# A change to a kernel

A Trainium2 kernel in Tile for eight cores. Each change is traced through the code before it is run; then its result is given, and at the end why.

## The inputs

From the reference program:

~~~python
D_MODEL = 1024
BATCH = 1
SEQ = 512
DEPTH = 2
CHUNK = 64
EPS = 1e-6
HEAD_DIM = 64
H_A = D_MODEL // (2 * HEAD_DIM)
A_PREV_CHUNKS = 8
MAX_REL_DIST = 256
H_B = D_MODEL // (2 * HEAD_DIM)
H_B_KV = H_B // 4
B_WINDOW = 128
B_PREV_CHUNKS = B_WINDOW // CHUNK
ATTN_PROJ = 3 * H_A * HEAD_DIM + H_B * HEAD_DIM + 2 * H_B_KV * HEAD_DIM
D_INNER = 2 * D_MODEL
SSM_HEAD_DIM = 64
SSM_HEADS = D_INNER // SSM_HEAD_DIM
SSM_GROUPS = 4
SSM_STATE = 128
SSM_CONV = 4
SSD_CHUNK = 64
SSM_CONV_CH = D_INNER + 2 * SSM_GROUPS * SSM_STATE
SSM_PROJ = D_INNER + SSM_CONV_CH + SSM_HEADS
D_FF = ((8 * D_MODEL // 3 + 127) // 128) * 128
FFN_CONV = 3
kernel_name = "chunk_causal_hybrid_attn_ssd_convffn"
_drawn_inputs = setup_float32
def setup_float32(seed: int = 0) -> dict:
    key = jax.random.key(0)
    ks = jax.random.split(key, 24)
    n_even, n_odd = (DEPTH + 1) // 2, DEPTH // 2
    nrm = lambda k, shape, scale: jax.random.normal(k, shape, jnp.float32) * scale
    dt0 = jnp.exp(jax.random.uniform(ks[15], (n_odd, SSM_HEADS), jnp.float32,
                                     np.log(1e-3), np.log(1e-1)))
    return {
        "x": nrm(ks[0], (BATCH, SEQ, D_MODEL), 1.0),
        "norm_mix": 1.0 + nrm(ks[1], (DEPTH, D_MODEL), 0.05),
        "norm_ffn": 1.0 + nrm(ks[2], (DEPTH, D_MODEL), 0.05),
        "attn_w_in": nrm(ks[3], (n_even, D_MODEL, ATTN_PROJ), D_MODEL ** -0.5),
        "attn_w_out": nrm(ks[4], (n_even, (H_A + H_B) * HEAD_DIM, D_MODEL), ((H_A + H_B) * HEAD_DIM) ** -0.5),
        "relpos_table": nrm(ks[5], (n_even, H_A, 2 * MAX_REL_DIST + 1), 0.2),
        "q_norm_a": 1.0 + nrm(ks[6], (n_even, HEAD_DIM), 0.05),
        "k_norm_a": 1.0 + nrm(ks[7], (n_even, HEAD_DIM), 0.05),
        "q_norm_b": 1.0 + nrm(ks[8], (n_even, HEAD_DIM), 0.05),
        "k_norm_b": 1.0 + nrm(ks[9], (n_even, HEAD_DIM), 0.05),
        "sinks": nrm(ks[10], (n_even, H_B), 0.5),
        "ssm_w_in": nrm(ks[11], (n_odd, D_MODEL, SSM_PROJ), D_MODEL ** -0.5),
        "ssm_conv_w": nrm(ks[12], (n_odd, SSM_CONV, SSM_CONV_CH), SSM_CONV ** -0.5),
        "ssm_conv_b": nrm(ks[13], (n_odd, SSM_CONV_CH), 0.02),
        "ssm_dt_bias": dt0 + jnp.log(-jnp.expm1(-dt0)),
        "ssm_a_log": jnp.log(jax.random.uniform(ks[14], (n_odd, SSM_HEADS), jnp.float32, 1.0, 16.0)),
        "ssm_d": 1.0 + nrm(ks[16], (n_odd, SSM_HEADS), 0.1),
        "ssm_norm": 1.0 + nrm(ks[17], (n_odd, D_INNER), 0.05),
        "ssm_w_out": nrm(ks[18], (n_odd, D_INNER, D_MODEL), D_INNER ** -0.5),
        "ffn_w_in": nrm(ks[19], (DEPTH, D_MODEL, 2 * D_FF), D_MODEL ** -0.5),
        "ffn_conv_w": nrm(ks[20], (DEPTH, FFN_CONV, D_FF), FFN_CONV ** -0.5),
        "ffn_conv_b": nrm(ks[21], (DEPTH, D_FF), 0.02),
        "ffn_w_out": nrm(ks[22], (DEPTH, D_FF, D_MODEL), D_FF ** -0.5),
    }
def setup_float32(seed=0):
    import zlib
    import numpy as np
    out = dict(_drawn_inputs(seed))
    spreads = {}
    factors = {'q_norm_a': 8.0,
     'k_norm_a': 8.0,
     'q_norm_b': 5.695,
     'k_norm_b': 4.854,
     'sinks': 3.01,
     'ssm_conv_b': 2.855,
     'ffn_conv_b': 3.706,
     'relpos_table': 3.413}
    for name, (base, spread) in spreads.items():
        noise = np.random.default_rng([zlib.crc32(name.encode()), seed]).standard_normal(out[name].shape)
        drawn = base * np.exp(spread * noise) if base else spread * noise
        out[name] = __import__('jax').numpy.asarray(drawn.astype(out[name].dtype))
    for name, factor in factors.items():
        out[name] = (out[name] * factor).astype(out[name].dtype)
    return out
def setup_inputs():
    return {k: jnp.asarray(v).astype(jnp.bfloat16) for k, v in setup_float32(0).items()}
~~~

## The kernel

This version passes the check below. Parts that the changes do not touch are left out, as marked.

~~~python
import contextlib
import numpy as np
import ml_dtypes
from concourse import mybir
import concourse.bass as bass
AX = ("core_a", "core_b", "hbm")
F32 = mybir.dt.float32
FR_ = mybir.dt.float32r
BF = mybir.dt.bfloat16
AF = mybir.ActivationFunctionType
OP = mybir.AluOpType
NEG = -1.0e30
EPS = 1e-6
G8 = [list(range(8))]
S = 512
NB = 2
T = S // NB
NT = T // 128
# ... lines 19 to 31 left out
def _consts():
    bf = ml_dtypes.bfloat16
    ident = np.eye(128, dtype=np.float32)
# ... lines 35 to 52 left out
class Planner:
    def __init__(self):
        self.free = dict.fromkeys("PVAGD", 0.0)
        self.rdy, self.who, self.done, self.threads = {}, {}, set(), []
# ... lines 57 to 84 left out
    def spawn(self, gen, prio, lag=None):
        if lag is None:
            lag = self.lag
        if not isinstance(lag, tuple):
            lag = lag, 0.0
        th = [gen, prio, self.now, None, lag]
        self.lag, old = lag, self.lag
        th[3] = next(gen, None)
        self.lag = old
        if th[3] is not None:
            self.threads.append(th)
    def run(self):
        while self.threads:
# ... lines 98 to 105 left out
            lo = min(b[0] for b in best)
            _, s, th = min((b for b in best if b[0] <= lo + 0.03), key=lambda b: b[2][1])
# ... lines 108 to 116 left out
class Engine:
# ... lines 118 to 135 left out
    def _cost(self, name, writes, reads, func, extra):
# ... lines 137 to 142 left out
        if self._key == "A":
            table = {AF.Ln: "L", AF.Exp: "L", AF.Silu: "S"}.get(func, self._plan.table)
            load = 1.28 if table != self._plan.table else 0
            if load:
                self._eng.preload_act_table_set({"L": "natural_log_exp_and_others", "S": "silu_and_others"}[table])
# ... lines 148 to 161 left out
def kernel(tc, ins, outs):
    nc = tc.nc
    out = outs[0]
    SP = nc.sync
    plan = Planner()
    PE, V, A, GP = (Engine(plan, e, k) for e, k in ((nc.tensor, "P"), (nc.vector, "V"), (nc.scalar, "A"), (nc.gpsimd, "G")))
    spawn = plan.spawn
    pid = SP.partition_id()
# ... lines 170 to 180 left out
    with st:
        W = st.enter_context(tc.sbuf_pool(name="wts", bufs=1))
        ps = st.enter_context(tc.psum_pool(name="ps", bufs=8))
        wk = st.enter_context(tc.sbuf_pool(name="wk", bufs=2))
        ET = mybir.EngineType
        st.enter_context(tc.manual_schedule(engines={ET.PE, ET.Activation, ET.DVE}))
        def pt(shape, dt=F32, name="ps"):
            return ps.tile(shape, dt, tag="ps", name=name)
        def mm(o, l, r, start, stop, **kw):
            return PE.matmul(o, l, r, start=start, stop=stop, **kw)
        xin = wk.tile([128, 4, 1024], BF, name="xin", tag="big", bufs=3)
        xsrc = ins["x"][0].rearrange("(t p) d -> p t d", p=128)
        identt = W.tile([128, 128], BF, name="identt")
# ... lines 194 to 203 left out
        nc.scalar.dma_start(out=identt[:], in_=id_d[:, :])
# ... lines 205 to 213 left out
        snk = W.tile([1, 2], BF, name="snk")
        nc.gpsimd.dma_start(out=snk[:, 0:1], in_=ins["sinks"][0:1, 0:1])
        GP.tensor_copy(ext[:, 385:640], ext[:, 384:385].to_broadcast([1, 255]))
        nc.gpsimd.dma_start(out=ext_d[:].unsqueeze(0), in_=ext[:])
        slp = W.tile([1, 1], F32, name="slp")
        for t in range(2):
            SP.dma_start(out=xin[:, t, :], in_=xsrc[:, t, :])
        for j, off in enumerate([pid * 64, 1536 + pid * 64, 512 + pid * 64, 2048 + pid4 * 64, 1024 + pid * 64, 2176 + pid4 * 64]):
            SP.dma_start(out=wa[:, :, j * 64:(j + 1) * 64],
                         in_=awi[0, :, bass.ds(off, 64)].rearrange("(k p) c -> p k c", p=128))
        SP.dma_start(out=slp[:], in_=sl_d[bass.ds(pid, 1), :])
        SP.dma_start(out=cb[:], in_=cb_d[:, :])
# ... lines 226 to 232 stand in the diff
        zc = W.tile([128, 1], F32, name="zc")
        onesf = W.tile([1, 128], F32, name="onesf")
        epsc = W.tile([128, 1], F32, name="epsc")
        onec = W.tile([128, 1], F32, name="onec")
        mhalf = W.tile([128, 1], F32, name="mhalf")
        gbuf = W.tile([119, 3, S + 2], BF, name="gbuf")
        dgF = [W.tile([119, 3, 3, 118], BF, name=f"dgF{l}") for l in range(2)]
        xbuf = W.tile([128, 4, S + 3], BF, name="xbuf")
        for tl, v in ((zc, 0.0), (onesf, 1.0), (epsc, EPS), (onec, 1.0), (mhalf, -0.5), (FR, 0.0)):
            V.memset(tl[:], v)
        GP.memset(gbuf[96:119], 1.0)
        GP.memset(gbuf[0:118, :, 0:2], 0.0)
        for l in range(2):
            V.memset(dgF[l][96:119, :, 0, :], 0.0)
        V.memset(xbuf[:, :, 0:3], 0.0)
        onesr = W.tile([128, 128], FR_, name="onesr")
        GP.tensor_copy(onesr[:], bo[:, 128:256])
        GP.tensor_copy(qn[64:128, 0, :], zc[64:128].to_broadcast([64, S]))
        GP.tensor_copy(qn[0:64, 1, :], zc[0:64].to_broadcast([64, S]))
        for l in range(2):
            V.memset(wf[l][:, :, 704:736], 0.0)
        xo = W.tile([128, 4, 128], BF, name="xo")
        SP.dma_start(out=xo[:], in_=ins["x"][0, :, bass.ds(pid * 128, 128)].rearrange("(t p) d -> p t d", p=128))
# ... lines 256 to 261 stand in the diff
            SP.dma_start(out=wo[64 * h:64 * h + 64], in_=awo[0, 512 * h:512 * h + 512, :].rearrange("(r p) c -> p r c", p=64))
        slow = []
        def load(out_, in_, chain):
            d = SP.dma_start(out=out_, in_=in_)
            if chain:
                if len(slow) >= 2:
                    tc.add_manual_dep(d.ins, slow[-2], mybir.DependencyInfo(mybir.DependencyClass.Sync, mybir.DependencyReason.DATA), reason="few loads in flight")
                slow.append(d.ins.name)
        def load_ffn(l, kp, rp):
            for k0 in range(0, 8, kp):
                for j in range(2):
                    load(wf[l][:, k0:k0 + kp, j * 352:(j + 1) * 352],
                         fin_[l, k0 * 128:(k0 + kp) * 128, bass.ds(pid * 352 + j * 2816, 352)].rearrange("(k p) c -> p k c", p=128), l)
            src = fwo[l].rearrange("(r q) c -> r q c", r=8)
            for r0 in range(0, 8, rp):
                load(w2[l][:117, r0:r0 + rp], src[r0:r0 + rp, 0:351, :].rearrange("r (p m) c -> p r m c", m=3), l)
            load(w2[l][117:118, :, 0, :], src[:, 351:352, :].rearrange("r p c -> p r c"), l)
        SP.dma_start(out=PRc[0:1, :], in_=ins["norm_mix"][1:2, bass.ds(pid * 128, 128)])
# ... lines 280 to 282 left out
        for tap in range(4):
            SP.dma_start(out=PRb[2 * tap:2 * tap + 2, :], in_=cw[0, tap, bass.ds(pid * 256, 256)].rearrange("(j p) -> j p", p=128))
        SP.dma_start(out=PRb[8:12, :], in_=cw[0, :, bass.ds(2048 + pid2 * 128, 128)])
        SP.dma_start(out=PRb[12:16, :], in_=cw[0, :, bass.ds(2560 + pid2 * 128, 128)])
        SP.dma_start(out=PRb[16:18, :], in_=scb[0, bass.ds(pid * 256, 256)].rearrange("(j p) -> j p", p=128))
        SP.dma_start(out=PRb[18:19, :], in_=scb[0:1, bass.ds(2048 + pid2 * 128, 128)])
        SP.dma_start(out=PRb[19:20, :], in_=scb[0:1, bass.ds(2560 + pid2 * 128, 128)])
        for l in range(2):
            for m in range(3):
                n = 117 if m else 118
                SP.dma_start(out=dgF[l][118:119, m, 0, 0:n], in_=fcb[l:l + 1, m:m + 3 * n - 2:3])
# ... lines 294 to 302 left out
        for j, nm in enumerate(("ssm_dt_bias", "ssm_a_log", "ssm_d")):
# ... lines 304 to 308 left out
        ident, flip = identt[:], cb[:, 0:128]
        arel, maskb, triu, gtm = cb[:, 128:384], cb[:, 384:640], cb[:, 640:768], cb[:, 768:896]
        blk, ones = bo[:, 0:128], bo[:, 128:256]
        identf = cf[:, 0:128]
        def rsq(o_, i_, scale):
            A.activation(o_, i_, AF.Ln, bias=epsc[0:o_.shape[0]], scale=scale)
            A.activation(o_, o_, AF.Exp, scale=-0.5)
        wr = [wk.tile([128, 8, 128], FR_, name="wr", tag="gat", bufs=4) for _ in range(3)]
        xT = [wk.tile([128, 8, T], FR_, name="xT", tag="big", bufs=3) for _ in range(2)]
# ... lines 318 to 329 left out
        def transposes(t, pX, h):
            for k in range(4 * h, 4 * h + 4):
                PE.transpose(pX[:, k, :], xin[:, t, k * 128:(k + 1) * 128], ident)
        def evac(eng, t, pX, h):
            dst = xT[t // 2][:, 4 * h:4 * h + 4, t % 2 * 128:t % 2 * 128 + 128]
            src = pX[:, 4 * h:4 * h + 4, :]
            if eng is V:
                V.tensor_copy(dst, src)
            else:
                A.activation(dst, src, AF.Copy)
        def xsquares(t):
            junk = wk.tile([128, 1024], BF, name="junk", tag="f2", bufs=4)
            A.activation(junk[:], xin[:, t, :], AF.Square, accum_out=ssx[:, t:t + 1])
        def xcols(b):
            c = slice(b * NT, (b + 1) * NT)
            yield after("V", ssx)
            V.tensor_scalar(out=mcol[b][:], in0=ssx[:, c], scalar1=1.0 / 1024, scalar2=EPS, op0=OP.mult, op1=OP.add)
# ... lines 347 to 349 left out
            A.activation(rcol[b][:], rcol[b][:], AF.Exp, scale=-0.5)
            done.add(f"rc{b}")
        def at(t, *tiles):
            for tl in tiles:
                plan.rdy[tl[:].tensor.name] = t
                plan.who[tl[:].tensor.name] = "D"
        def foldw(j, h, a=False):
            if a:
                for k in range(4 * h, 4 * h + 4):
                    A.activation(wr[j][:, k, :], wa[:, k, j * 128:(j + 1) * 128], AF.Copy, scale=gT[:, k:k + 1])
                return
            V.tensor_tensor(out=wr[j][:, 4 * h:4 * h + 4], in0=wa[:, 4 * h:4 * h + 4, j * 128:(j + 1) * 128], in1=gT[:, 4 * h:4 * h + 4].unsqueeze(2).to_broadcast([128, 4, 128]), op=OP.mult)
        def filler(n):
            pw = pt([128, 128])
            for _ in range(n):
                mm(pw[:], ident, ident, True, True)
        def warm(n):
            pw = pt([128, 128])
            for _ in range(n):
                mm(pw[:], ident, ident, True, True)
        at(3.0, identt, PRa)
# ... lines 371 to 377 left out
        at(13.6, FR)
# ... lines 379 to 381 left out
        PE.transpose(pP[:], PRa[0:8, :], ident[0:8, 0:8])
        V.tensor_copy(gT[:], pP[:])
        warm(8)
        px = [pt([128, 8, 128], BF) for _ in range(2)]
# ... lines 386 to 398 left out
        xsquares(1)
        at(8.0, bk[0], qn, onesr)
        at(14.0, bk[1])
        at(18.0, wf[0])
        at(20.0, w2[0])
        at(40.0, ws)
        at(50.0, wso, wf[1], w2[1])
        x0 = W.tile([128, S], F32, name="x0")
        kn = W.tile([128, S], FR_, name="kn")
        vT = W.tile([128, 4, 128], BF, name="vT")
        xres1 = W.tile([128, S], F32, name="xres1")
        ss = W.tile([128, 3], F32, name="ss")
# ... lines 411 to 417 stand in the diff
        hb = W.tile([128, 3, 4], F32, name="hb")
        def prep_bias():
            pP2 = pt([128, 4])
            mm(pP2[:, 0:1], ones[0:1, :], snk[:, 0:1], True, True)
            mm(pP2[:, 1:2], onesf[:], slp[:], True, True)
            V.tensor_copy(ss[:, 0:2], pP2[:, 0:2])
            V.tensor_scalar(out=nsink, in0=pP2[:, 0:1], scalar1=-1.0, scalar2=None, op0=OP.mult)
            V.tensor_scalar(out=nslope[:], in0=ss[:, 1:2], scalar1=-1.0, scalar2=None, op0=OP.mult)
            V.scalar_tensor_tensor(out=bB[:], in0=arel, scalar=nslope[:], in1=maskb, op0=OP.mult, op1=OP.add)
        def prep_x0():
            yield after("P", xo)
            pX = pt([128, 4, 128], BF)
            for t in range(4):
                PE.transpose(pX[:, t, :], xo[:, t, :], ident)
            yield after("A", pX)
            A.activation(x0[:], pX[:].rearrange("p a b -> p (a b)"), AF.Copy)
        def dgf(l):
            for m in range(3):
                for tap in range(3):
                    c = 3 * l + tap
                    if l or m == 0:
                        yield after("A", fw)
                        A.activation(dgF[l][0:118, m, tap, :], ident[0:118, 0:118], AF.Copy, scale=fw[:, m, c:c + 1])
                        continue
                    yield after("G", fw)
# ... lines 443 to 453 stand in the diff
            yield after("V", pc)
            V.tensor_copy(prc[:], pc[:, 0:3])
            done.add("cols")
        def diagonals():
            yield after("P", PRb)
            pb = pt([128, 20], BF)
            PE.transpose(pb[:], PRb[:], ident[0:20, 0:20])
            yield after("V", pb)
            V.tensor_copy(prb[:], pb[:])
            for m in (2, 3, 0, 1):
                for tap in range(4):
                    yield after("V", prb)
                    col = 2 * tap + m if m < 2 else 4 * m + tap
                    V.tensor_scalar(out=dgS[:, m, tap, :], in0=ident, scalar1=prb[:, col:col + 1], scalar2=None, op0=OP.mult)
            done.add("dgS")
        def prep_ssm():
            ph = pt([128, 12])
            mm(ph[:], ones[0:1, :], hr[:].rearrange("p j h -> p (j h)"), True, True)
# ... lines 472 to 476 left out
            V.tensor_scalar(out=hb[:, 1, :], in0=hb[:, 1, :], scalar1=-1.0, scalar2=None, op0=OP.mult)
            for t in range(2):
                for u in range(2):
                    P = slice(64 * u, 64 * u + 64)
                    yield after("V", hb)
                    V.tensor_scalar(out=dgD[P, t, :], in0=ident[P], scalar1=hb[P, 2, 2 * t + u:2 * t + u + 1], scalar2=None, op0=OP.mult)
        gmix, gffn = prc[:, 0:1], [prc[:, 1:2], prc[:, 2:3]]
        done = plan.done
        def after(eng, *deps):
            return eng, deps
        def in_turn(t, ins):
# ... lines 488 to 494 stand in the diff
                tc.hold_ready_signals(G8, held[-1], stream=stream)
            with tc.collective(replica_groups=G8, shared_outs=list(dst), sems=len(dst), stream=stream) as cc:
                incs = [cc.remote_dma_broadcast_einops(d, s, remote_sem=r, repeat="R p f -> S p R f") for d, s, r in zip(dst, src, cc.sems)]
                for d, r, inc in zip(dst, cc.sems, incs):
# ... lines 499 to 512 stand in the diff
            tsl = slice(t0, t0 + T)
            i0, i1 = b * NT, (b + 1) * NT - 1
            pqk = [pt([128, T]) for _ in range(2)]
            sqk = [wk.tile([128, T], BF, name=f"sqk{m}", tag="sqk", bufs=4) for m in range(2)]
            dgm = wk.tile([128, NT, 128], FR_, name="dg")
            rqk = [wk.tile([128, T], F32, name=f"rqk{m}", tag="rqk", bufs=4) for m in range(2)]
            ms_ = slice(b * NT, (b + 1) * NT)
            def diag():
                yield after("E", f"m{b}")
                for i in range(NT):
                    yield after("V", mcol[b], identt)
                    V.tensor_scalar(out=dgm[:, i, :], in0=ident, scalar1=mcol[b][:, i:i + 1], scalar2=EPS, op0=OP.mult, op1=OP.mult)
                done.add(f"dg{b}")
            def norm(m):
                yield after("A", pqk[m])
                A.activation(sqk[m][:], pqk[m][:], AF.Square)
                yield after("E", f"dg{b}")
                yield after("P", sqk[m], dgm, bo, onesr)
                pms = pt([128, T])
                mm(pms[:], blk, sqk[m][:], True, False)
                mm(pms[:], onesr[:], dgm[:].rearrange("p i t -> p (i t)"), False, True)
                yield after("A", pms)
                A.activation(rqk[m][:], pms[:], AF.Ln)
                A.activation(rqk[m][:], rqk[m][:], AF.Exp, scale=-0.5)
                done.add(f"e{m}{b}")
                for h, P in enumerate((slice(0, 64), slice(64, 128))) if m == 0 else ():
                    yield after("V", rqk[m], qn)
                    V.scalar_tensor_tensor(out=qn[P, h, tsl], in0=pqk[0][P, :], scalar=wq[P], in1=rqk[0][P, :], op0=OP.mult, op1=OP.mult)
                if m:
                    yield after("V", rqk[m])
                    V.scalar_tensor_tensor(out=kn[:, tsl], in0=pqk[1][:], scalar=wkk, in1=rqk[1][:], op0=OP.mult, op1=OP.mult)
                done.add(f"n{m}{b}")
            def values():
                pv = pt([128, NT, 128])
                for i in range(NT):
                  for k0 in (0, 4):
                    yield after("P", wr[2], xT[b], "wr2")
                    for k in range(k0, k0 + 4):
                        mm(pv[:, i, :], xT[b][:, k, i * 128:(i + 1) * 128], wr[2][:, k, :], k == 0, k == 7)
                yield after("E", f"rc{b}")
                yield after("V", pv, rcol[b])
                V.tensor_tensor(out=vT[:, b * NT:(b + 1) * NT, :], in0=pv[:], in1=rcol[b][:].unsqueeze(2).to_broadcast([128, NT, 128]), op=OP.mult)
                done.add(f"v{b}")
            spawn(diag(), [-2, b])
            yield after("E", f"xT{b}")
            for m in (0, 1):
                yield after("P", wr[m], xT[b], *(["wr1"] if m else []))
                for k in range(8):
                    if k % 2 == 0 and b:
                        yield after("P")
                    mm(pqk[m][:], wr[m][:, k, :], xT[b][:, k, :], k == 0, k == 7)
                spawn(norm(m), [0, b])
            spawn(values(), [1, 0, b], 0.15 + 0.6 * b)
            yield after("E", f"n0{b}", f"n1{b}")
            tk = plan.rdy[kn[:].tensor.name]
            done.add(f"kv{b}")
            yield after("E", "kv0", "bias", kn, qn)
            pk = {}
            def unit(h, i):
# ... lines 572 to 575 left out
                mm(pm[:], qn[:, h, i * 128:(i + 1) * 128], kn[:, j0 * 128:(i + 1) * 128], True, False)
                for j in range(j0, i + 1):
                    D = i - j
                    bias = bB if h else bk[D // 2]
                    c = D * 128 % 256
                    mm(pm[:, (j - j0) * 128:(j - j0 + 1) * 128], bias[:, c:c + 128], ident if h else flip, False, j == i)
                yield after("V", pm)
                ng = wk.tile([128, 1], F32, name="ng", bufs=4)
# ... lines 584 to 587 left out
                den = wk.tile([128, 2], F32, name="den", bufs=4)
                pq = wk.tile([128, 512], BF, name="pqe", tag="gm", bufs=4)
# ... lines 590 to 610 left out
            def outs_of(h, po):
# ... lines 612 to 618 left out
                P = slice(64 * h, 64 * h + 64)
# ... lines 620 to 638 left out
        def attn_out(b, oall):
            yield after("E", "cols")
            yield after("A", x0)
            pg = scaled(b, x0, gffn[0])
# ... lines 643 to 654 left out
        def residual(b, psum, pg, prev, nxt, g, gnext):
# ... lines 656 to 664 left out
            xg = wk.tile([128, 8, T], BF, name="xg", tag="gat", bufs=4)
            xs = wk.tile([128, 8, NT], F32, name="xs")
# ... lines 667 to 682 left out
            return xg, xs, pgn
        def rstd(xs, out_):
            yield after("V", xs)
            ms = wk.tile([128, NT], F32, name="ms")
            V.tensor_reduce(out=ms[:], in_=xs[:].rearrange("p r t -> p t r"), axis=mybir.AxisListType.X, op=OP.add)
            yield after("G", ms)
            rsc = wk.tile([128, NT], F32, name="rsc")
            GP.tensor_tensor(out=rsc[:], in0=ms[:], in1=mhalf[:].to_broadcast([128, NT]), op=OP.pow)
            out_["c"] = rsc
            yield after("V", rsc)
            dg = wk.tile([128, NT, 128], FR_, name="dg")
            for i in range(NT):
                V.tensor_scalar(out=dg[:, i, :], in0=identf, scalar1=rsc[:, i:i + 1], scalar2=None, op0=OP.mult)
            yield after("P", dg)
            pr = pt([128, T])
            mm(pr[:], onesr[:], dg[:].rearrange("p i t -> p (i t)"), True, True)
            out_["r"] = wk.tile([128, T], F32, name="rs")
            A.activation(out_["r"][:], pr[:], AF.Copy)
            done.add(out_["key"])
        def ffn_in(l, b, xg):
            t0 = b * T
            key = f"f{l}{b}"
            xg, xs, pg = xg
            xv = xg
            R = {"key": key + "rs"}
            spawn(rstd(xs, R), [-2, b])
            yield after("P", xg, wf[l])
            bk_ = {}
            def proj(dst, base):
                for k in range(8):
                    if k % 4 == 0:
                        yield after("P")
                    mm(dst, wf[l][:, k, base:base + 352:3], xv[:, k, :], k == 0, k == 7)
            def conv(d, m):
                for tap in range(3):
                    n = 118 if tap else 119
                    mm(d, dgF[l][0:n, m, tap, :], gbuf[0:n, m, t0 + tap:t0 + tap + T], tap == 0, tap == 2)
            def tail(m0, n, act):
                yield after("E", key + "rs", f"{key}g{m0}", f"f{l}0h{m0}" if b else f"f{l - 1}1h{m0}" if l else "kv0")
                rb = R["r"][0:118].unsqueeze(1).to_broadcast([118, n, T])
                yield after("V", R["r"], bk_["g", m0][0])
                V.tensor_tensor(out=gbuf[0:118, m0:m0 + n, 2 + t0:2 + t0 + T], in0=bk_["g", m0][1], in1=rb, op=OP.mult)
                tg = plan.rdy[gbuf[:].tensor.name]
                done.add(f"{key}h{m0}")
                yield after("E", f"dgF{l}")
                yield after("P", gbuf, dgF[l])
                pc = pt([118, n, T])
                for m in range(m0, m0 + n):
                    conv(pc[:, m - m0, :], m)
                yield after("E", f"{key}u{m0}")
                up = wk.tile([118, n, T], BF, name=f"up{m0}")
                yield after("V", bk_["u", m0][0])
                V.tensor_tensor(out=up[:], in0=bk_["u", m0][1], in1=rb, op=OP.mult)
                e = wk.tile([118, 2, T], BF, name="e", tag="e", bufs=2)
                yield after("A", pc, "@S")
                A.activation(e[:, 0:n], pc[:], AF.Silu)
                yield after("V", e)
                V.tensor_tensor(out=act, in0=e[:, 0:n], in1=up[:], op=OP.mult)
                dst = wk.tile([118, 8, n * T], BF, name="aB" if m0 else "aA", tag="aB" if m0 else "big", bufs=2 if m0 else 3)
                acts.append(dst)
                done.add(f"{key}a{m0}")
# ... lines 744 to 746 left out
            spawn(tail(0, 2, actA[:]), [0, b])
            spawn(tail(2, 1, actB[:]), [0, b])
            for m0, n in ((0, 2), (2, 1)):
                for kind in "gu":
                    t = bk_.get(("g", 2), (None,))[0] if m0 else None
                    if t is None:
                        t = pt([118, 2, T])
                    for m in range(m0, m0 + n):
                        c = (m - m0) if m0 == 0 else (0 if kind == "g" else 1)
                        yield from proj(t[:, c, :], m if kind == "g" else 352 + m)
                    bk_[kind, m0] = (t, t[:, 0:n, :] if m0 == 0 or kind == "g" else t[:, 1:2, :])
                    done.add(f"{key}{kind}{m0}")
            yield after("E", key + "a0", key + "a2")
            if acts[0].shape[2] != 2 * T:
# ... lines 761 to 766 stand in the diff
            for m in range(3):
                yield after("P", aA if m < 2 else aB)
                p = p or pt([128, T])
                for r in range(8):
                    if r == 4:
                        yield after("P")
                    rhs = aA[:, r, m * T:(m + 1) * T] if m < 2 else aB[:, r, :]
                    n = 117 if m else 118
                    mm(p[:], w2[0][0:n, r, m, :], rhs[0:n], r + m == 0, r == 7 and m == 2)
            return (yield from residual(b, p, pg, prev, nxt, g, gffn[1]))
        def ssm_core(b, xg):
            t0 = b * T
            key = f"s{b}"
            xg, xs, pg = xg
            xv = xg
            R = {"key": key + "rs"}
            yield after("E", "ssm")
            spawn(rstd(xs, R), [-2, b])
            yield after("P", xg, ws)
            pdt = pt([128, NT, 4])
            for c in range(NT):
                cs = slice(c * 128, (c + 1) * 128)
                for k in range(8):
                    mm(pdt[:, c, 0:4], xv[:, k, cs], ws[:, k, 768:772], k == 0, k == 7)
            D = {}
            def steps():
                yield after("E", key + "rs")
                rsc = R["c"]
                yield after("V", pdt, rsc)
                u = wk.tile([128, NT, 4], F32, name="u")
                V.tensor_tensor(out=u[:], in0=pdt[:], in1=rsc[:].unsqueeze(2).to_broadcast([128, NT, 4]), op=OP.mult)
# ... lines 798 to 801 left out
                V.scalar_tensor_tensor(out=na[:], in0=u[:], scalar=-1.0, in1=u[:], op0=OP.mult, op1=OP.min)
                yield after("A", na, "@L")
                A.activation(na[:], na[:], AF.Exp)
                A.activation(na[:], na[:], AF.Ln, bias=onec[:])
# ... lines 806 to 810 left out
                V.tensor_tensor(out=dA[:], in0=dt[:], in1=hb[:, 1, :].unsqueeze(1).to_broadcast([128, NT, 4]), op=OP.mult)
# ... lines 812 to 816 left out
                for c in range(NT):
                    Rm[c] = wk.tile([128, 4, 128], BF, name="R")
                    for h in range(4):
                        (GP if c else V).tensor_scalar(out=Rm[c][:, h, :], in0=triu, scalar1=dA[:, c, h:h + 1], scalar2=None, op0=OP.mult)
# ... lines 821 to 826 left out
                for c in range(NT):
# ... lines 828 to 830 left out
                    if c == 0:
                        pw = pt([128, NT, 4])
                        mm(pw[:].rearrange("p c h -> p (c h)"), gtm, dAb[:].rearrange("p c h -> p (c h)"), True, True)
                        jobs.append((wx[:], pw[:]))
                    pseg = pt([128, 4, 128])
                    mm(pseg[:].rearrange("p h l -> p (h l)"), gtm, Rf, True, True)
                    D["dec", c] = wk.tile([128, 4, 128], BF, name="dec")
                    jobs.append((D["dec", c][:], pseg[:]))
                    if b * NT + c > 0:
                        pac = pt([128, 4, 128])
                        mm(pac[:].rearrange("p h l -> p (h l)"), ones, Rf, True, True)
# ... lines 842 to 847 left out
            def conv(h, bank):
# ... lines 849 to 855 left out
                cv = pt([128, 2, T])
# ... lines 857 to 865 left out
            def proj(dst, c0):
                for k in range(8):
                    if k % 4 == 0:
                        yield after("P")
                    mm(dst, ws[:, k, c0:c0 + 128], xv[:, k, :], k == 0, k == 7)
# ... lines 871 to 880 left out
            def chunk(c):
# ... lines 882 to 934 left out
                for h in range(4):
                    dst = py[(h % 2) * 64:(h % 2) * 64 + 64, h // 2, :]
                    mm(dst, xd[:, h, :], Gm[:, h, :], True, False, skip_group_check=True)
                    if cc > 0:
                        mm(dst, sbf[:, h, :], ce[:, h, :], False, False, skip_group_check=True)
                    mm(dst, dgD[:, h // 2, (h % 2) * 64:(h % 2) * 64 + 64], xa[:, h // 2, cs], False, True, skip_group_check=True)
                yield after("E", key + "sz")
                yield after("V", py, D["sz"])
                yb = wk.tile([128, 2, 128], BF, name="yb")
                V.tensor_tensor(out=yb[:], in0=py[:], in1=D["sz"][:, :, cs], op=OP.mult)
                yc = wk.tile([128, 8, 2, 128], BF, name="yc", tag="gat" if b else "aB", bufs=4 if b else 2)
# ... lines 946 to 950 left out
                for m in range(2):
                    mm(pq[:], ysq[:, m, :], ones[:, 0:1], m == 0, m == 1)
                yield after("V", pq)
                yq = wk.tile([128, 1], F32, name="yq")
                V.tensor_scalar(out=yq[:], in0=pq[:], scalar1=1.0 / 512, scalar2=EPS / 2, op0=OP.mult, op1=OP.add)
                ys = wk.tile([128, 8, 1], F32, name="ys")
                collect([yc[:].rearrange("p r m t -> p r (m t)"), ys[:]], [yb[:].rearrange("p m t -> p (m t)"), yq[:]], f"y{c}")
                ycs[c] = yc, ys
                done.add(f"{key}y{c}")
            ycs = {}
            spawn(steps(), [-1, b])
            bx1 = pt([128, 2, T])
            spawn(conv(1, bx1), [0, b])
            for i in range(2):
                yield from proj(bx1[:, i, :], 512 + 128 * i)
            done.add(key + "x1")
            bx0 = pt([128, 2, T])
            spawn(conv(0, bx0), [0, b])
            for i in range(2):
                yield from proj(bx0[:, i, :], 256 + 128 * i)
            done.add(key + "x0")
            bz = pt([128, 2, T])
            spawn(zgate(bz), [0, b])
            for i in range(2):
                yield from proj(bz[:, i, :], 128 * i)
            done.add(key + "z")
            for c in range(NT):
                spawn(chunk(c), [0, b])
            yield after("E", key + "y0", key + "y1")
            return ycs, pg
        def ssm_out(b, y):
            ycs, pg = y
            po = pt([128, T])
            def piece(i):
# ... lines 985 to 991 left out
                yield after("E", "wso")
                yield after("P", yc, wso)
                pg = pt([128, 4, 128])
                for g in range(4):
                    for q in range(4):
                        mm(pg[:, g, :], yc[:, 2 * g + q // 2, q % 2, :], wso[:, 4 * g + q, :], q == 0, q == 3)
                sg = wk.tile([128, 4, 128], FR_, name="sg", tag="f2", bufs=4)
                for g in range(4):
                    yield after("A", rg, pg)
                    A.activation(sg[:, g, :], pg[:, g, :], AF.Copy, scale=rg[:, g:g + 1])
                yield after("P", sg)
                for g in range(4):
                    mm(po[:, i * 128:(i + 1) * 128], sg[:, g, :], identr[:], g == 0, g == 3)
                done.add(f"w{b}{i}")
            for i in range(NT):
                spawn(piece(i), [0, b])
# ... lines 1008 to 1030 stand in the diff
            collect(fall, [f[:] for f in fo], f"b{b}")
# ... lines 1032 to 1037 stand in the diff
            rank[b][1] = 1
            xg = yield from attn_out(b, oall)
            rank[b][1] = 4
            act = yield from ffn_in(0, b, xg)
            rank[b][1] = 2
            xg = yield from ffn_out(b, act, xres1, x0, gmix)
            rank[b][1] = 5
            yall = yield from ssm_core(b, xg)
# ... lines 1046 to 1052 stand in the diff
            spawn(xcols(0), [-2])
            yield after("P", PRq)
            pQ = pt([128, 2], BF)
            PE.transpose(pQ[:], PRq[:], ident[0:2, 0:2])
            yield after("V", pQ)
            V.tensor_copy(prm[:], pQ[:])
            V.tensor_scalar(out=wq[:], in0=prm[:, 0:1], scalar1=0.125, scalar2=None, op0=OP.mult)
            at(7.8, wa)
            for h in range(2):
                yield after("V", wa)
                foldw(1, h)
            done.add("wr1")
            spawn(third(), [2], 0.1)
        def third():
            yield after("E", "dg0")
# ... lines 1068 to 1072 left out
        def second():
            def square(t):
                yield after("E", "e10")
# ... lines 1076 to 1086 left out
            for t in (2, 3):
                spawn(square(t), [0, 1, 1], 0.8)
            spawn(turn(2, V, "V"), [0, 1, 0], 0.0)
            spawn(turn(3, A, "A"), [0, 1, 0], 0.0)
            yield after("E", "xe2", "xe3")
            done.add("xT1")
            yield after("E", "sqx2", "sqx3")
            spawn(xcols(1), [-1])
        def preps():
            yield after("V", bk[0])
            V.memset(bk[0][0:64, 0:64], NEG)
            yield after("E", "dg0")
            yield after("P", slp, snk)
            plan.in_turn = in_turn
            prep_bias()
            done.add("bias")
            yield after("P", FR)
            yield from prep_cols()
            spawn(dgf(0), [0, 2], 0.6)
            spawn(prep_x0(), [0, 1], 0.45)
            yield after("V", cf)
            V.tensor_copy(identr[:], identf)
            yield after("E", "x11")
            yield after("P", hr)
            yield from prep_ssm()
            done.add("ssm")
            yield from diagonals()
            yield after("P", PRg)
            pg = pt([128, 16], BF)
            PE.transpose(pg[:], PRg[:], ident[0:16, 0:16])
            yield after("V", pg)
            V.tensor_copy(prg[:], pg[:])
            spawn(late(), [5], (0.2, 0.2))
        def late():
            for k0 in range(0, 16, 4):
                for k in range(k0, k0 + 4):
                    yield after("V", wso, prg)
                    V.tensor_scalar(out=wso[:, k, :], in0=wso[:, k, :], scalar1=prg[:, k:k + 1], scalar2=None, op0=OP.mult)
            done.add("wso")
            yield from dgf(1)
        done.update(("x2", "x3", "xT0"))
        plan.rdy["x2"], plan.rdy["x3"] = 11.8, 12.6
        plan.filler = filler
# ... lines 1130 to 1136 left out
~~~

## The check

Each version is built for the chip and then run in the instruction-level simulator with its race detector on. The run must end, and the outputs must be finite and agree with the reference within bounds. A version can fail by a data race, a semaphore race, a deadlock, NaN or inf, wrong values, a read of memory that it has not written, or a refusal by the build. The simulator fills memory that was never written with NaN and refuses most reads of bytes that still belong to an earlier tile. Tile gives a tile its slot at its first write; tiles of one tag take their slots in the order in which the code first writes them, while other ready work may be reordered; a deadlock over slots is found when the kernel is built.

## Change 1, to the kernel above

~~~diff
--- before.py
+++ after.py
@@ -226,7 +226,7 @@
         for t in range(2, 4):
             SP.dma_start(out=xin[:, t, :], in_=xsrc[:, t, :])
         cw, scb = ins["ssm_conv_w"], ins["ssm_conv_b"]
-        FR = W.tile([6, 354], BF, name="FR")
+        FR = W.tile([7, 354], BF, name="FR")
         wf = [W.tile([128, 8, 736], BF, name=f"wf{l}") for l in range(2)]
         w2 = [W.tile([128, 8, 3, 128], BF, name=f"w2{l}") for l in range(2)]
         qn = W.tile([128, 2, S], FR_, name="qn")
@@ -256,6 +256,7 @@
         SP.dma_start(out=cf[:], in_=cf_d[:, :])
         fin_, fcw, fcb, fwo = ins["ffn_w_in"], ins["ffn_conv_w"], ins["ffn_conv_b"], ins["ffn_w_out"]
         SP.dma_start(out=FR[0:6, 0:352], in_=fcw[:, :, bass.ds(pid * 352, 352)].rearrange("l t c -> (l t) c"))
+        SP.dma_start(out=FR[6:7, 0:352], in_=fcb[1:2, :])
         wo = W.tile([128, 8, 128], BF, name="wo")
         awo = ins["attn_w_out"]
         for h in range(2):
@@ -411,7 +412,7 @@
         sinkc, nsink = ss[:, 0:1], ss[:, 2:3]
         nslope = W.tile([128, 1], F32, name="nslope")
         bB = W.tile([128, 256], BF, name="bB")
-        fw = W.tile([118, 3, 6], F32, name="fw")
+        fw = W.tile([118, 3, 7], F32, name="fw")
         state = W.tile([128, 4, 64], F32, name="state")
         dgS = W.tile([128, 4, 4, 128], BF, name="dgS")
         dgD = W.tile([128, 2, 128], BF, name="dgD")
@@ -443,11 +444,11 @@
                     GP.tensor_scalar(out=dgF[l][0:118, m, tap, :], in0=ident[0:118, 0:118], scalar1=fw[:, m, c:c + 1], scalar2=None, op0=OP.mult)
             done.add(f"dgF{l}")
         def prep_cols():
-            pf = pt([128, 3, 6], BF)
+            pf = pt([128, 3, 8], BF)
             for m in range(3):
-                PE.transpose(pf[0:118, m, :], FR[:, m:m + 352:3], ident[0:6, 0:6])
+                PE.transpose(pf[0:118, m, 0:7], FR[:, m:m + 352:3], ident[0:7, 0:7])
             yield after("V", pf)
-            V.tensor_copy(fw[:], pf[0:118])
+            V.tensor_copy(fw[:], pf[0:118, :, 0:7])
             yield after("P", PRc)
             pc = pt([128, 4], BF)
             PE.transpose(pc[:, 0:3], PRc[:], ident[0:3, 0:3])
@@ -488,7 +489,7 @@
             if plan.pool:
                 tc.add_manual_dep(ins, plan.pool[-1][1].name, mybir.DependencyInfo(mybir.DependencyClass.NoSync, mybir.DependencyReason.DATA), reason="order of the plan")
             plan.pool.append((t, ins))
-        def collect(dst, src, stream):
+        def collect(dst, src, stream, names=None):
             ready = max(plan.ready([s], "G") for s in src[:1])
             held = [i for t, i in plan.pool if t <= ready - 2.0]
             if held:
@@ -499,14 +500,18 @@
                     cc.wait_inc(r, inc, acquire=[d])
             for trig in cc.triggers:
                 in_turn(max(ready, plan.free["G"]), trig.ins)
-            for d, s in zip(dst, src):
+            for i, (d, s) in enumerate(zip(dst, src)):
                 print("COLL", d.tensor.name, round(max(plan.ready([s], "G"), plan.free["G"]), 2))
                 cols = int(np.prod(s.shape[1:])) * (2 if s.dtype == F32 else 1)
                 t = max(plan.ready([s], "G"), plan.free["G"])
                 plan.free["G"] = t + 0.15
                 t = max(t + 0.5, plan.free["D"])
                 plan.free["D"] = t + 0.0057 * cols
-                plan.rdy[d.tensor.name] = t + 0.7 + 0.0057 * cols
+                if names:
+                    plan.rdy[names[i]] = t + 0.7 + 0.0057 * cols
+                    done.add(names[i])
+                if not i or d.tensor.name != dst[i - 1].tensor.name:
+                    plan.rdy[d.tensor.name] = t + 0.7 + 0.0057 * cols
                 plan.who[d.tensor.name] = "D"
         def attn_core(b):
             t0 = b * T
@@ -761,6 +766,67 @@
                 acts.reverse()
             collect([a[:] for a in acts], [actA[:].rearrange("p m t -> p (m t)"), actB[:].rearrange("p m t -> p (m t)")], f"b{b}")
             return acts + [pg]
+        def ffn_last(l, b, xg):
+            t0 = b * T
+            key = f"f{l}{b}"
+            xg, xs, pg = xg
+            R = {"key": key + "rs"}
+            spawn(rstd(xs, R), [-2, b])
+            yield after("P", xg, wf[l])
+            bk_ = {}
+            def proj(dst, base):
+                for k in range(8):
+                    if k % 4 == 0:
+                        yield after("P")
+                    mm(dst, wf[l][:, k, base:base + 352:3], xg[:, k, :], k == 0, k == 7)
+            def tail(m):
+                yield after("E", key + "rs", f"{key}g{m}", f"f{l}0h{m & 2}")
+                yield after("V", R["r"], bk_["g", m][0])
+                V.tensor_tensor(out=gbuf[0:118, m, 2 + t0:2 + t0 + T], in0=bk_["g", m][1], in1=R["r"][0:118], op=OP.mult)
+                if m == 1:
+                    yield after("P", gbuf, dgF[l])
+                    pc = pt([118, T])
+                    for tap in range(3):
+                        n = 118 if tap else 119
+                        mm(pc[:], dgF[l][0:n, m, tap, :], gbuf[0:n, m, t0 + tap:t0 + tap + T], tap == 0, tap == 2)
+                else:
+                    pc = wk.tile([118, T], F32, name="cv", tag="f2", bufs=4)
+                    for tap in range(3):
+                        i = gbuf[0:118, m, t0 + tap:t0 + tap + T]
+                        if tap == 0:
+                            yield after("A", gbuf, fw)
+                            A.activation(pc[:], i, AF.Identity, bias=fw[:, m, 3 * l + 3:3 * l + 4], scale=fw[:, m, 3 * l:3 * l + 1])
+                        else:
+                            yield after("V", pc)
+                            V.scalar_tensor_tensor(out=pc[:], in0=i, scalar=fw[:, m, 3 * l + tap:3 * l + tap + 1], in1=pc[:], op0=OP.mult, op1=OP.add)
+                e = wk.tile([118, 2, T], BF, name="e", tag="e", bufs=2)
+                yield after("A", pc, "@S")
+                A.activation(e[:, 0], pc[:], AF.Silu)
+                yield after("E", f"{key}u{m}")
+                up = wk.tile([118, T], BF, name=f"upl{m}", tag="rqk", bufs=4)
+                yield after("V", bk_["u", m][0])
+                V.tensor_tensor(out=up[:], in0=bk_["u", m][1], in1=R["r"][0:118], op=OP.mult)
+                yield after("V", e)
+                V.tensor_tensor(out=act[m][:], in0=e[:, 0], in1=up[:], op=OP.mult)
+                done.add(f"{key}a{m}")
+            act = [wk.tile([118, T], BF, name=f"act{m}", tag="sqk", bufs=4) for m in range(3)]
+            for m in last:
+                spawn(tail(m), [-1, b])
+            for kind in "gu":
+                for m in last:
+                    t, c = {"g1": (0, 0), "g0": (0, 1), "g2": (1, 0), "u1": (2, 0), "u0": (2, 1), "u2": (1, 1)}[f"{kind}{m}"]
+                    if c == 0:
+                        bk_["t", t] = pt([118, 2, T])
+                    t = bk_["t", t]
+                    yield from proj(t[:, c, :], m if kind == "g" else 352 + m)
+                    bk_[kind, m] = t, t[:, c, :]
+                    done.add(f"{key}{kind}{m}")
+            yield after("E", *[f"{key}a{m}" for m in range(3)])
+            a01 = wk.tile([118, 2, 8, T], BF, name="a01", tag="big", bufs=3)
+            a2 = wk.tile([118, 8, T], BF, name="a2", tag="aB", bufs=2)
+            dst = [a01[:, 0], a01[:, 1], a2[:]]
+            collect([dst[m] for m in last], [act[m][:] for m in last], f"b{b}", [f"{key}r{m}" for m in last])
+            return dst
         def ffn_out(b, act, prev, nxt, g):
             aA, aB, pg = act
             p = None
@@ -1008,23 +1074,37 @@
             yield after("E", *[f"w{b}{i}" for i in range(NT)])
             return (yield from residual(b, po, pg, x0, xres1, gffn[1], None))
         def final(b, act):
-            aA, aB, _ = act
             t0 = b * T
             fo = [wk.tile([128, 128], BF, name=f"fo{i}") for i in range(NT)]
             fa = wk.tile([128, NT, 8, 128], BF, name="fa", tag="gat", bufs=4)
             fall = [fa[:, i] for i in range(NT)]
             p = [pt([128, 128]) for _ in range(NT)]
-            for i in range(NT):
-                yield after("P")
-                mm(p[i][:], xres1[:, t0 + i * 128:t0 + (i + 1) * 128], identf, True, False)
-            for i in range(NT):
-                for m in range(3):
-                    q0 = i * 128
-                    yield after("P", aA if m < 2 else aB)
+            if b:
+                piece = {m: (f"f1{b}r{m}", act[m]) for m in range(3)}
+                hi = wk.tile([128, T], BF, name="xhi", tag="rqk", bufs=4)
+                lo = wk.tile([128, T], BF, name="xlo", tag="rqk", bufs=4)
+                yield after("A", xres1)
+                A.activation(hi[:], xres1[:, t0:t0 + T], AF.Copy)
+                yield after("V", xres1, hi)
+                V.tensor_tensor(out=lo[:], in0=xres1[:, t0:t0 + T], in1=hi[:], op=OP.subtract)
+            else:
+                aA, aB, _ = act
+                piece = {0: (aA, aA[:, :, 0:T]), 1: (aA, aA[:, :, T:2 * T]), 2: (aB, aB[:])}
+                for i in range(NT):
+                    yield after("P")
+                    mm(p[i][:], xres1[:, t0 + i * 128:t0 + (i + 1) * 128], identf, True, False)
+            for m in last:
+                key, a = piece[m]
+                for i in range(NT):
+                    yield after("P", key)
                     for r in range(8):
-                        lhs = aA[:, r, m * T + q0:m * T + q0 + 128] if m < 2 else aB[:, r, q0:q0 + 128]
                         n = 117 if m else 118
-                        mm(p[i][:], lhs[0:n], w2[1][0:n, r, m, :], False, r == 7 and m == 2)
+                        mm(p[i][:], a[0:n, r, i * 128:(i + 1) * 128], w2[1][0:n, r, m, :], bool(b) and r == 0 and m == last[0], r == 7 and m == last[-1])
+                if b and m == last[0]:
+                    for i in range(NT):
+                        yield after("P", hi, lo)
+                        for x in (hi, lo):
+                            mm(p[i][:], x[:, i * 128:(i + 1) * 128], identt[:], False, False)
             for i in range(NT):
                 yield after("V", p[i])
                 V.tensor_copy(fo[i][:], p[i][:])
@@ -1032,6 +1112,7 @@
             for i in range(NT):
                 SP.dma_start(out=out[0, t0 + i * 128:t0 + (i + 1) * 128, :].rearrange("p (r f) -> p r f", r=8), in_=fall[i])
         rank = {b: [1, 0, b] for b in range(NB)}
+        last = (1, 0, 2)
         def block(b):
             rank[b][1] = 0
             oall = yield from attn_core(b)
@@ -1046,7 +1127,7 @@
             rank[b][1] = 3
             xg = yield from ssm_out(b, yall)
             rank[b][1] = 6
-            act = yield from ffn_in(1, b, xg)
+            act = yield from (ffn_last if b else ffn_in)(1, b, xg)
             rank[b][1] = 9
             yield from final(b, act)
         def first():
~~~

### Trace

1. Hunks in order.
 - `FR` grows from 6 to 7 partitions.
 - A new SP load writes `FR[6:7, 0:352]` from `fcb[1:2, :]`.
 - `fw` goes from 6 to 7 columns per `m`.
 - `prep_cols` transposes 7 rows into `pf`, now `[128, 3, 8]`, and copies columns 0:7.
 - `collect` takes `names`, sets plan times under them, and skips the plan time of a repeated tensor.
 - `ffn_last` is new: tags `f2`, `e`, `rqk`, `sqk`, `big`, `aB`, three PSUM tiles, one three-part collective.
 - `final` runs m-outer, with `hi`/`lo` on tag `rqk` for b = 1.
 - `last = (1, 0, 2)` is new, and `block` picks `ffn_last` for b = 1.

2. `FR` and its order. `V.memset` covers all of `FR` (`(FR, 0.0)` in the loop) and is written in the code before both loads, so Tile orders the memset before the DMAs. Row 6, columns 352 and 353, stay zero. The slice `m:m + 352:3` for m = 0, 1, 2 gives 118 elements ending at 351, 352 and 353, inside width 354. The new row is covered by memory that has been written.

3. Shape of the new load. The destination `FR[6:7, 0:352]` is [1, 352]. The source name is bound two lines above: `fin_, fcw, fcb, fwo = ins["ffn_w_in"], ins["ffn_conv_w"], ins["ffn_conv_b"], ins["ffn_w_out"]`. From the inputs, `ffn_conv_b` is `(DEPTH, D_FF)`. 8·1024//3 = 2730; (2730 + 127)//128 = 22; D_FF = 22·128 = 2816. So `fcb[1:2, :]` is [1, 2816] at this line, against 352.

4. Could `fcb` already be the core's slice? The neighbour load of the taps cuts its own part: `fcw[:, :, bass.ds(pid * 352, 352)]`, from the same tuple. The later bias load, `in_=fcb[l:l + 1, m:m + 3 * n - 2:3]`, names no `pid`, yet the base kernel passes and each core needs its own 352 biases. Its indices run to m + 351, so there `fcb` stands for a 352-wide view. Between the two places lie lines 280 to 282, left out, where a rebinding can sit. It would come after the new load at line 259. The left-out stretches that precede the binding at line 257 can matter only by replacing the entry in `ins`. The deciding line is unseen. On the printed lines the new load sees the full 2816-wide tensor.

5. What follows from 352 against 2816? The source has 2464 more elements than the destination, and a DMA copy has no reading that fits. The builder must refuse such a copy when the instruction is made; this happens before any simulation. Were such a copy accepted, it would run past the row, and every core would also take its first 352 biases from core 0's share. Either is a fault; the refusal comes first.

6. Transpose operands. `pf[0:118, m, 0:7]` is bf16 with 7 elements. The Trainium skill's PSUM page says a 2-byte transpose writes pairs in one word and an odd last slot is paired with zero. With rows of 8 elements, each `m` starts at byte 16·m and the zero lands in column 7, which is not read. A row of 7 would have broken this; 8 does not.

7. `fw` indices for l = 1: taps at 3, 4, 5 and bias at `3 * l + 3` = 6. That is row 6 of `FR`, layer 1. `dgf` still uses `c = 3 * l + tap`, at most 5. These agree.

8. `ffn_last` gating. Tail m = 1 waits `f10h0`, m = 0 `f10h0`, m = 2 `f10h2` (`m & 2`). `ffn_in(1, 0, ...)` adds exactly those. So columns 256 and 257 of `gbuf`, the two carried tokens, are written first. `R["r"]` is read only after `key + "rs"`. The `dgF1` event is dropped for m = 1; `late` emits `dgf(1)` far earlier, and block 0's tail waits for that event before its own convolution. No printed line forces it before block 1's tail, so this remains a small open risk.

9. PSUM in `ffn_last`. Order g1, g0, g2, u1, u0, u2 goes to (0,0), (0,1), (1,0), (2,0), (2,1), (1,1). Each accumulation group closes before the next in its bank opens. u2 starts in tile 1 after g2 is complete; its `first_mm` clears bits and leaves the data. V's read of g2 and PE's write of u2 in one bank are serialised by Tile.

10. The `cv` path. `A.activation(..., AF.Identity, bias=..., scale=...)` takes fp32 [118, 1] operands; both inputs of `scalar_tensor_tensor` start at partition 0, so no quadrant mismatch. `cv` is 1024 bytes in tag `f2`, whose `junk` is 2048. In place is elementwise aligned.

11. Slots. `upl` uses three `rqk` slots and then `hi` and `lo` need two of four; each `upl` is dead after its `act` product. `act` uses three of four `sqk`. `a01` is 2·8·256·2 = 8192 bytes, equal to `xT`. No tag grows, and no wait cycle shows.

12. Collective. `fall = [fa[:, i] ...]` already passes two views of one tile, so `a01[:, 0]` and `a01[:, 1]` take the same form. `dst` and `act` are both walked by `last`, and `names` likewise, so `f11r1` pairs with piece 1.

13. `final`, b = 1: start is true at m = 1, r = 0 for each `p[i]`; `hi` and `lo` add with the identity; stop is at m = 2, r = 7. The two `p[i]` occupy separate banks. bf16 high plus remainder keeps the residual accurate. For b = 0 the fp32 identity product starts the group and the rest accumulate. Values hold.

14. Weighing. Everything past the load closes, apart from the small ordering doubt in step 8. The load of step 3 is met first and on every schedule: 2816 elements into 352, unless an unseen line has already narrowed `fcb`. The forecast is a refusal by the build at `FR[6:7, 0:352]`.

Verdict before the run: the build refuses it (chance of passing: 27 in 100).

### Result

The version passed the check.

## Why change 1 passed

A near version was refused by the build:

~~~text
ValueError: Not enough space for pool "wk" with 112.75 kb per partition, max_allocated=0 in MemoryType.SB. There was 109.875 kb per partition left
Pool allocated at kernel.py:212
~~~

From that version to this one:

~~~diff
--- before.py
+++ after.py
@@ -804,5 +804,5 @@
                 A.activation(e[:, 0], pc[:], AF.Silu)
                 yield after("E", f"{key}u{m}")
-                up = wk.tile([118, T], BF, name=f"upl{m}", tag="upl", bufs=2)
+                up = wk.tile([118, T], BF, name=f"upl{m}", tag="rqk", bufs=4)
                 yield after("V", bk_["u", m][0])
                 V.tensor_tensor(out=up[:], in0=bk_["u", m][1], in1=R["r"][0:118], op=OP.mult)
@@ -810,5 +810,5 @@
                 V.tensor_tensor(out=act[m][:], in0=e[:, 0], in1=up[:], op=OP.mult)
                 done.add(f"{key}a{m}")
-            act = [wk.tile([118, T], BF, name=f"act{m}", bufs=1) for m in range(3)]
+            act = [wk.tile([118, T], BF, name=f"act{m}", tag="sqk", bufs=4) for m in range(3)]
             for m in last:
                 spawn(tail(m), [-1, b])
@@ -1082,6 +1082,6 @@
             if b:
                 piece = {m: (f"f1{b}r{m}", act[m]) for m in range(3)}
-                hi = wk.tile([128, T], BF, name="xhi", bufs=1)
-                lo = wk.tile([128, T], BF, name="xlo", bufs=1)
+                hi = wk.tile([128, T], BF, name="xhi", tag="rqk", bufs=4)
+                lo = wk.tile([128, T], BF, name="xlo", tag="rqk", bufs=4)
                 yield after("A", xres1)
                 A.activation(hi[:], xres1[:, t0:t0 + T], AF.Copy)
~~~

The tightest place is the space of pool `wk`. Eight of the bf16 tiles that the change adds matter here: three `upl`, three `act`, `xhi` and `xlo`. Each takes 256 × 2 = 512 bytes per partition.

The near version gave them their own storage: `tag="upl", bufs=2` (1024 bytes), three `act` tiles at `bufs=1` (1536) and `xhi` and `xlo` (1024). That is 3584 bytes, or 3.5 KiB. The message, which supplies the deciding limit, says 112.75 asked against 109.875 left, so 2.875 over. Without those tags the pool comes to 109.25, about 0.625 KiB under; this subtraction assumes nothing else differs, as the printed diff shows.

`tag="rqk", bufs=4` and `tag="sqk", bufs=4` put the tiles into slots the pool already pays for. An `rqk` slot is sized by the fp32 `[128, T]` tile (1024 bytes) and an `sqk` slot by a bf16 one (512), so neither grows. `cv` (1024) also fits `f2`, which `junk` sizes at 2048, and `a01` (8192) equals `xT` in `big`.

Sharing does not block: in the printed lines the earlier `rqk` and `sqk` tiles belong to attention, and each `upl` is last read by the `act` product, before `final` writes `hi`.

On a chip. No chip run of this version is shown, and a pass in the simulator leaves that open.

The trace in hindsight. Steps 3 to 5 went wrong, and step 14 and the verdict rest on them. Step 3 took the width of `fcb` from the reference's `(DEPTH, D_FF)` and declared `fcb[1:2, :]` to be [1, 2816]; the run shows that the copy into `FR[6:7, 0:352]` is accepted and gives right values.

The printed evidence was in step 4: the passing kernel loads biases with `fcb[l:l + 1, m:m + 3 * n - 2:3]`, with no `pid`, although each core needs its own 352, and its indices end at 351. So the name already stood for a per-core view there. Step 4 saw this and granted that the deciding line is unseen, but then preferred a rebinding after the new load, which no printed line shows, to an entry of `ins` that was already narrowed. Step 5 built the refusal on that reading. Where `fcb` is narrowed is not printed; the run shows only that it is narrow at the new load.

Two smaller slips changed nothing. Step 1 counts three PSUM tiles in `ffn_last`, but `tail` takes a fourth, `pc`, for m = 1. Step 4 says that the bias indices run to m + 351, but with n = 117 for m = 1 and 2 they end at 349 and 350.

Step 11 reached the right reason, that no tag grows, but did not count what separate tags would cost. Step 8's doubt about `dgF1` did not fail in this run; no printed event closes it, and the run shows only the order that this build emitted.

To carry over. When a change adds tiles to a nearly full pool, check that each new tile's own storage still fits, or that it takes an existing tag, fits that tag's largest tile, and finds one of that tag's slots free, or freed by reads that do not wait for it. Take an operand's width from its uses in the passing kernel as well as from the reference's shape.
